# A change to a kernel

A Trainium2 kernel in raw Bass. Each change is traced through the code before it is run; then its result is given, and at the end why.

## The inputs

From the reference program:

~~~python
D_MODEL = 1024
BATCH = 1
SEQ = 256
DEPTH = 2
CHUNK = 64
NORM_EPS = 1e-6
A_HEAD_DIM = 64
A_WIDTH = D_MODEL // 2
A_HEADS = A_WIDTH // A_HEAD_DIM
A_DECAY_LORA = 64
A_ICLR_LORA = 64
A_VRES_LORA = 32
A_GATE_LORA = 128
A_GN_EPS = 64e-5
B_HEAD_DIM = 128
B_WIDTH = D_MODEL // 2
B_HEADS = B_WIDTH // B_HEAD_DIM
B_CONV = 4
EVEN_IN = 3 * A_WIDTH + 4 * B_WIDTH + 2 * B_HEADS
MIX_WIDTH = A_WIDTH + B_WIDTH
C_HEAD_DIM = 64
C_HEADS = D_MODEL // C_HEAD_DIM
C_WIDTH = C_HEADS * C_HEAD_DIM
C_WINDOW_CHUNKS = 8
C_MAX_REL = 256
D_FF = 4 * D_MODEL
PLE_DIM = 256
N_EVEN = (DEPTH + 1) // 2
N_ODD = DEPTH // 2
GRID_W = 64
CTX_LEN = 256
HEAD_DIM = 64
Q_BLOCK = 128
ROPE_THETA = 10000.0
EPS = 1e-6
MIX_HALF = D_MODEL // 2
NA_HEADS = MIX_HALF // HEAD_DIM
NA_WIN_R = 8
NA_WIN_C = 16
DA_VDIM = 2 * HEAD_DIM
DA_HEADS = MIX_HALF // DA_VDIM
GQA_Q_HEADS = MIX_HALF // HEAD_DIM
GQA_KV_HEADS = GQA_Q_HEADS // 4
HY_WIDTH = MIX_HALF
HY_EMB_DIM = 33
HY_FILTER_ORDER = 64
def setup_inputs(seed=0):
    out = dict(first_inputs(seed))
    for name, value in second_inputs(seed + 1).items():
        if name != "x":
            out[name + "_2"] = value
    return out
def setup_inputs(seed=0):
    import zlib
    import numpy as np
    out = dict(_drawn_inputs(seed))
    spreads = {}
    factors = {'rwkv_w1': 5.432,
     'rwkv_w2': 5.354,
     'rwkv_k_k': 3.618,
     'rwkv_ln_g': 2.963,
     'rwkv_ln_b': 6.437,
     'gdn_norm_g': 2.847,
     'attn_q_g': 8.0,
     'attn_k_g': 8.0,
     'ffn_conv_b_2': 8.0,
     'na_q_gain_2': 8.0,
     'na_k_gain_2': 8.0,
     'na_rpb_2': 200.0,
     'da_q_gain_2': 8.0,
     'da_k_gain_2': 8.0,
     'da_lambda_q1_2': 8.0,
     'da_lambda_k1_2': 6.979,
     'da_lambda_q2_2': 8.0,
     'da_lambda_k2_2': 8.0,
     'da_subln_gain_2': 6.721,
     'gqa_q_gain_2': 8.0,
     'gqa_k_gain_2': 8.0,
     'hy_conv_b_2': 5.446,
     'hy_freq_2': 8.0}
    for name, (base, spread) in spreads.items():
        noise = np.random.default_rng([zlib.crc32(name.encode()), seed]).standard_normal(out[name].shape)
        drawn = base * np.exp(spread * noise) if base else spread * noise
        out[name] = jnp.asarray(drawn.astype(out[name].dtype))
    for name, factor in factors.items():
        out[name] = (out[name] * factor).astype(out[name].dtype)
    return out
~~~

## The kernel

This version passes the check below. Parts that the changes do not touch are left out, as marked.

~~~python
from contextlib import ExitStack
import math
import numpy as np
import concourse.bass as bass
from concourse import mybir
ACT = mybir.ActivationFunctionType
ALU = mybir.AluOpType
AX = mybir.AxisListType
F32 = mybir.dt.float32
P = 128
D = 1024
KT = D // P
SEQ = 256
CH = 64
RING = 3
# ... lines 16 to 75 left out
    tt = np.arange(n)[:, None].astype(np.float64)
# ... lines 77 to 113 left out
    at, out = 0, {}
# ... lines 115 to 124 left out
    at, out = 0, {}
# ... lines 126 to 130 left out
CPLAN, NCOL = column_plan()
# ... lines 132 to 143 left out
    def one(self):
        self.n += self.by
        return self.by
    def wait_ge(self, sem, n):
        key = str(sem)
        if n > self.seen.get(key, 0):
            self.eng.wait_ge(sem, n)
            self.seen[key] = n
    def mark(self, *names):
        for name in names:
            self.marks[name] = (self.done, self.n)
def build(nc, T, out, counts):
    with ExitStack() as ctx:
        def sb(name, shape):
            return ctx.enter_context(nc.sbuf_tensor(name, shape, F32))
        def sem(name):
            return ctx.enter_context(nc.semaphore(name))
        tensor_done, scalar_done, vector_done = sem("tensor_done"), sem("scalar_done"), sem("vector_done")
# ... lines 162 to 172 left out
        X = sb("X", [P, 4, D])
        HT = sb("HT", [P, KT, 512])
# ... lines 175 to 181 left out
        ADR = sb("ADR", [P, 512])[:, :]
# ... lines 183 to 188 left out
        def C(name, i=0, n=1):
            a, _ = CPLAN[name]
            return CP[:, a + i:a + i + n]
# ... lines 192 to 195 left out
        class Arena:
            def __init__(self, at=0):
                self.at = at
            def take(self, *shape):
                n = int(np.prod(shape))
                v = arena[:, self.at:self.at + n]
                self.at += n
                assert self.at <= AR, (self.at, AR)
                names = "abc"[:len(shape)]
                if len(shape) > 1:
                    v = v.rearrange("p (" + " ".join(names) + ") -> p " + " ".join(names),
                                    **{names[i]: shape[i] for i in range(1, len(shape))})
                return v
        SM = small
# ... lines 210 to 216 stand in the diff
                return 0
            return marks[name][1]
        state = {"bank": 0, "last": [None] * 8, "w": 0}
        pe = Steps(nc.tensor, tensor_done, marks)
        act = Steps(nc.scalar, scalar_done, marks)
        dve = Steps(nc.vector, vector_done, marks)
        def open_bank(name, b=None):
            if b is None:
                b = state["bank"] % 8
                state["bank"] += 1
            if state["last"][b]:
                reader, n = marks.get("read " + state["last"][b], (scalar_done, 0))
                pe.wait_ge(reader, n)
            state["last"][b] = name
            banks[name] = b
            return PS[b]
        def full(e, name):
            e.wait_ge(tensor_done, at(name))
            return PS[banks.get(name, 0)]
        def weight(name):
            i = WAT[name]
            assert i == state["w"], (name, i, state["w"])
            pe.wait_ge(slot_loaded[i % RING], 16 * (i // RING + 1))
            state["w"] += 1
            return ring[:, i % RING, :]
        def mm(out_, lhsT, rhs, start, stop):
            return nc.tensor.matmul(out_, lhsT, rhs, start=start, stop=stop, skip_group_check=True)
        def weight_used(ins, name):
            ins.then_inc(tensor_done, pe.one())
            pe.mark("slot of " + name)
        def pe_feature_block(wname, label, tok=SEQ, kt=KT, tiles=4, act_of=None, m0=0, col=None, after=None):
            w = weight(wname)
            w = w[:, 0:kt * tiles * P].rearrange("p (k c) -> p k c", k=kt)
            per = 512 // tok
            act_of = act_of or (lambda k: HT[:, k, 0:tok])
            for m in range(tiles):
# ... lines 253 to 257 left out
                if m == tiles - 1:
# ... lines 259 to 263 left out
        def pe_token_blocks(wnames, kts, label, lhs, tiles=2):
            pss = []
# ... lines 266 to 281 left out
        def pe_seven(label, chunks, lhs, SA, TB, ready):
            pss = {}
            k0 = 0
            for n, (names, kt) in enumerate(chunks):
                hk, end = kt // 2, n == len(chunks) - 1
                w0, w1 = (weight(x)[:, 0:kt * 512].rearrange("p (k c) -> p k c", k=kt) for x in names)
                S, B = SA[n % len(SA)], TB
                pe.wait_ge(vector_done, at(ready(n)))
                left = {1: lambda k: lhs(k0 + k, 0), 2: lambda k: lhs(k0 + hk + k, 0), 3: lambda k: S[:, 3, k, :],
                        4: lambda k: lhs(k0 + hk + k, 1), 5: lambda k: S[:, 0, k, :], 6: lambda k: S[:, 1, k, :], 7: lambda k: S[:, 2, k, :]}
                right = {1: lambda k: w0[:, k, :], 2: lambda k: w0[:, hk + k, :], 3: lambda k: w1[:, hk + k, :],
                         4: lambda k: B[:, 3, k, :], 5: lambda k: B[:, 0, k, :], 6: lambda k: B[:, 1, k, :], 7: lambda k: B[:, 2, k, :]}
                for j in (1, 2, 5, 7, 6, 3, 4) if end else (1, 2, 3, 5, 7, 6, 4):
                    if n == 0:
                        pss[j] = open_bank(f"{label} m{j}")
                    if j in (3, 5, 6, 7):
                        pe.wait_ge(vector_done, at(f"{label} left{n}"))
                    if j > 3:
                        pe.wait_ge(vector_done, at(f"{label} right{n}.{j}"))
# ... lines 301 to 309 left out
        def dve_left_sums(label, n, a, S, bufs=2):
# ... lines 311 to 313 left out
            A11, A12, A21, A22 = a[:, 0:hk, 0:P], a[:, hk:, 0:P], a[:, 0:hk, P:SEQ], a[:, hk:, P:SEQ]
            S1, S2, S3, S4 = (S[:, i, 0:hk, :] for i in range(4))
            dve.wait_ge(vector_done, dve.n)
            tt(S1, A21, A22, ALU.add).then_inc(vector_done, dve.one())
            tt(S3, A11, A21, ALU.subtract).then_inc(vector_done, dve.one())
# ... lines 319 to 323 left out
        def dve_right_sums(label, n, names, kt, TB):
# ... lines 325 to 329 left out
            w0, w1 = (ring[:, WAT[x] % RING, 0:kt * 512].rearrange("p (k c) -> p k c", k=kt) for x in names)
# ... lines 331 to 338 left out
            dve.mark(f"{label} right{n}.6", f"summed {names[1]}")
            dve.wait_ge(vector_done, dve.n)
            tt(T4, T2, B21, ALU.subtract).then_inc(vector_done, dve.one())
            dve.mark(f"{label} right{n}.4", f"summed {names[0]}")
# ... lines 343 to 345 left out
        def dve_seven(label, U, ready):
# ... lines 347 to 373 left out
            dve.mark(f"read {label} m3", ready(0))
            add(X10, X10, full(dve, f"{label} m4")[:, :], ALU.subtract)
            dve.wait_ge(vector_done, dve.n)
            dve.mark(f"read {label} m4", ready(1))
        def pe_seven_rows(label, names, groups, S, T, act_of, n):
            w0, w1 = (weight(x).rearrange("p (k c) -> p k c", k=KT) for x in names)
            hk = KT // 2
            for q, ms in enumerate(groups):
                b = {c: open_bank(f"{label} {c}{q}") for c in "xzwy"}
                c0 = ms[0] * P
# ... lines 384 to 390 stand in the diff
                    if j in (5, 7, 6, 3):
                        pe.wait_ge(vector_done, at(f"{label} sum{q}.{j}"))
                    if j == 2:
                        pe.wait_ge(scalar_done, at(f"{label} m1 out{q}"))
                    if j == 3:
                        pe.wait_ge(scalar_done, at(f"{label} m5 out{q}"))
                    if j == 4:
                        pe.wait_ge(vector_done, at(f"{label} m7 used{q}"))
                    for i, m in enumerate(ms):
                        for k in range(hk):
                            last = mm(b[into[j]][:, i * n:(i + 1) * n], left[j](k, m), right[j](k), j in (1, 5, 7, 6) and i == 0 and k == 0, j in (2, 6, 3, 4) and k == hk - 1)
                    last.then_inc(tensor_done, pe.one())
                    pe.mark(f"{label} p{q}.{j}")
                    if j in (2, 4) and q == len(groups) - 1:
                        pe.mark(f"slot of {names[0 if j == 2 else 1]}")
                for c, j in (("x", 2), ("z", 3), ("w", 4), ("y", 6)):
                    marks[f"{label} {c}{q}"] = marks[f"{label} p{q}.{j}"]
        def dve_row_sums(label, q, names, cols, S, which, prev=None):
            w0, w1 = (ring[:, WAT[x] % RING, :].rearrange("p (k c) -> p k c", k=KT)[:, :, cols] for x in names)
            for x in names:
                dve.wait_ge(slot_loaded[WAT[x] % RING], 16 * (WAT[x] // RING + 1))
# ... lines 412 to 417 stand in the diff
                    if prev:
                        dve.wait_ge(tensor_done, at(f"{prev} p{q}.{j}"))
                    if j in (6, 3):
                        dve.wait_ge(vector_done, dve.n)
                    tt(d, a, b, op).then_inc(vector_done, dve.one())
                    dve.mark(f"{label} sum{q}.{j}")
            if which[-1] == 3:
                dve.mark(*(f"summed {x}" for x in names))
        def dve_token_sums(label, h0, h1, T):
            hk = KT // 2
            B11, B21, B12, B22 = h0[:, 0:hk], h0[:, hk:], h1[:, 0:hk], h1[:, hk:]
            tt(T[0], B12, B11, ALU.subtract).then_inc(vector_done, dve.one())
            tt(T[2], B22, B12, ALU.subtract).then_inc(vector_done, dve.one())
            dve.wait_ge(vector_done, dve.n)
            tt(T[1], B22, T[0], ALU.subtract).then_inc(vector_done, dve.one())
            dve.wait_ge(vector_done, dve.n)
            tt(T[3], B21, T[1], ALU.subtract).then_inc(vector_done, dve.one())
            dve.wait_ge(vector_done, dve.n)
        def act_seven_copy(label, q, j, dst):
            act.wait_ge(tensor_done, at(f"{label} p{q}.{j}"))
            activation(dst, PS[banks.get(f"{label} {'x' if j == 1 else 'z'}{q}", 0)][:, :], ACT.Copy).then_inc(scalar_done, act.one())
            act.mark(f"{label} m{j} out{q}")
        def dve_seven_q(label, q, M5):
            dve.wait_ge(scalar_done, at(f"{label} m5 out{q}"))
            dve.wait_ge(tensor_done, at(f"{label} p{q}.7"))
            tt(M5, M5, PS[banks.get(f"{label} w{q}", 0)][:, :], ALU.add).then_inc(vector_done, dve.one())
            dve.mark(f"{label} m7 used{q}")
        def dve_seven_u(label, q, M1):
            dve.wait_ge(scalar_done, at(f"{label} m1 out{q}"))
            tt(M1, M1, full(dve, f"{label} y{q}")[:, :], ALU.add).then_inc(vector_done, dve.one())
            dve.mark(f"read {label} y{q}")
            dve.wait_ge(vector_done, dve.n)
        def dve_seven_c(label, q, c, dst, U, view):
            tt(dst, view(U), view(full(dve, f"{label} {c}{q}")[:, :]), ALU.add).then_inc(vector_done, dve.one())
            dve.mark(f"read {label} {c}{q}")
        def dve_seven_gated(label, U, E, tiles, gate, ready):
# ... lines 454 to 456 left out
            def place(d, t, h):
                c = slice(h * 512, (h + 1) * 512)
                op(d, d, gate(tiles[t])[:, c], ALU.mult)
                op(X[:, tiles[t], c], X[:, tiles[t], c], d)
            dve.wait_ge(scalar_done, at(f"{label} m1 out"))
            op(E[:, 0, :], U, full(dve, f"{label} m2")[:, :])
# ... lines 463 to 485 left out
        def pe_turn(label, srcs):
            ps = open_bank(label)
            for i, s in enumerate(srcs):
                last = nc.tensor.transpose(ps[:, i * P:(i + 1) * P], s, K("ident"))
            last.then_inc(tensor_done, pe.one())
            pe.mark(label)
        def copy_out(e, label, dst, src=None):
            ps = full(e, label)
            s = ps[:, :] if src is None else src(ps)
            if e is act:
                nc.scalar.activation(dst, s, ACT.Copy).then_inc(e.done, e.one())
# ... lines 497 to 503 left out
        tt = nc.vector.tensor_tensor
        ts = nc.vector.tensor_scalar
        stt = nc.vector.scalar_tensor_tensor
# ... lines 507 to 509 left out
        def act_norm(label, tiles, junk):
            for t in tiles:
                act.wait_ge(vector_done, at(f"{label} x{t}"))
                activation(junk[:, t % 2, :], X[:, t, :], ACT.Square, accum_out=SS[:, t:t + 1]).then_inc(scalar_done, act.one())
                act.wait_ge(scalar_done, act.n)
                activation(RS[:, t:t + 1], SS[:, t:t + 1], ACT.Sqrt, bias=K("eps"), scale=1.0 / D).then_inc(scalar_done, act.one())
                act.mark(f"{label} rms{t}")
        def dve_norm(label, tiles, xn, scale, shift=None, finish=None):
            def turned(t):
                for h in range(2):
                    n = f"{label} turned {t}.{h}"
                    ps = full(dve, n)
                    dst = HT[:, 4 * h:4 * h + 4, t * P:(t + 1) * P]
                    tt(dst, ps[:, :].rearrange("p (k c) -> p k c", k=4), bc(scale(t)[:, 4 * h:4 * h + 4], [P, 4, P]),
                       ALU.mult).then_inc(vector_done, dve.one())
                    dve.mark("read " + n)
                    if shift:
                        dve.wait_ge(vector_done, dve.n)
                        tt(dst, dst, bc(shift(t)[:, 4 * h:4 * h + 4], [P, 4, P]), ALU.add).then_inc(vector_done, dve.one())
                dve.wait_ge(vector_done, dve.n)
                dve.mark(f"{label} ready {t}")
            n = len(tiles)
            for i in range(n + 2):
                if i < n:
                    t = tiles[i]
                    if finish:
                        finish(t)
                    dve.wait_ge(vector_done, dve.n)
                    dve.mark(f"{label} x{t}")
                if 1 <= i <= n:
                    t = tiles[i - 1]
                    dve.wait_ge(scalar_done, at(f"{label} rms{t}"))
                    nc.vector.reciprocal(RS[:, t:t + 1], RS[:, t:t + 1]).then_inc(vector_done, dve.one())
                    dve.wait_ge(vector_done, dve.n)
                    if i >= 3:
                        dve.wait_ge(tensor_done, at(f"{label} turned {tiles[i - 3]}.1"))
                    ts(xn[:, t % 2, :], X[:, t, :], RS[:, t:t + 1], None, ALU.mult).then_inc(vector_done, dve.one())
                    dve.wait_ge(vector_done, dve.n)
                    dve.mark(f"{label} xn {t}")
                if i >= 2:
                    turned(tiles[i - 2])
        def pe_norm(label, tiles, xn):
            for t in tiles:
                pe.wait_ge(vector_done, at(f"{label} xn {t}"))
                for h in range(2):
                    pe_turn(f"{label} turned {t}.{h}", [xn[:, t % 2, (4 * h + i) * P:(4 * h + i + 1) * P] for i in range(4)])
            pe.wait_ge(vector_done, at(f"{label} ready {tiles[-1]}"))
        def pe_turn_all(label, src, tiles, parts=8):
# ... lines 558 to 561 left out
            pe.wait_ge(scalar_done, at(label + " ready"))
        def act_turn_all(label, tiles):
            for t in tiles:
                for h in range(2):
                    n = f"{label} turned {t}.{h}"
                    ps = full(act, n)
                    activation(HT[:, 4 * h:4 * h + 4, t * P:(t + 1) * P], ps[:, :].rearrange("p (k c) -> p k c", k=4), ACT.Copy).then_inc(scalar_done, act.one())
# ... lines 569 to 571 left out
        def dve_head_norm(label, src, sq, gains):
# ... lines 573 to 579 left out
            for a, b, g in gains:
                stt(src[:, a:b], src[:, a:b], g, sq[:, a:b], ALU.mult, ALU.mult).then_inc(vector_done, dve.one())
            dve.wait_ge(vector_done, dve.n)
            dve.mark(label + " normed")
        def pe_head_norm(label, sq, n, which="head_ones"):
            pe.wait_ge(vector_done, at(label + " sq"))
            for i in range(n):
                ps = open_bank(f"{label} ss{i}")
                mm(ps[:, :], K(which), sq[:, i * 512:(i + 1) * 512], True, True).then_inc(tensor_done, pe.one())
                pe.mark(f"{label} ss{i}")
        def act_head_norm(label, sq, n, scale, eps="eps"):
            for i in range(n):
                ps = full(act, f"{label} ss{i}")
                activation(sq[:, i * 512:(i + 1) * 512], ps[:, :], ACT.Sqrt, bias=K(eps), scale=scale).then_inc(scalar_done, act.one())
# ... lines 594 to 636 left out
        def act_pairs(label, steps, PB):
            n = len(steps)
            for i in range(n + 3):
                if i < n:
                    u, st = steps[i], pair_stats(i)
                    np_ = len(u["parts"])
                    if i >= 3:
                        act.wait_ge(tensor_done, at(f"{label} turned{i - 3}"))
# ... lines 645 to 665 left out
        def dve_pairs(label, steps, PB, lam=None, sums=None, junk=None):
            n = len(steps)
            for i in range(n + 3):
                if i < n:
                    u, st = steps[i], pair_stats(i)
                    np_ = len(u["parts"])
                    for s in range(2):
                        ps = full(dve, f"{label} s{i}.{s}")
                        if u["added"]:
                            if i >= 3:
                                dve.wait_ge(tensor_done, at(f"{label} turned{i - 3}"))
# ... lines 677 to 686 left out
                if 1 <= i < n + 1:
# ... lines 688 to 693 left out
                    if u["lam"]:
                        stt(st[:, 12:12 + np_], st[:, 4:4 + np_], lam, st[:, 8 + np_:8 + 2 * np_], ALU.mult, ALU.mult).then_inc(vector_done, dve.one())
# ... lines 696 to 700 left out
                    else:
                        for s in range(2):
                            for p, (a, b) in enumerate(u["parts"]):
                                c = 8 + s * np_ + p
                                ts(PB[:, j % 3, s, a:b], PB[:, j % 3, s, a:b], st[:, c:c + 1], None, ALU.mult).then_inc(vector_done, dve.one())
# ... lines 706 to 713 left out
                if i >= 3 and steps[i - 3]["lam"]:
                    u, st = steps[i - 3], pair_stats(i - 3)
                    ps = full(dve, f"{label} o{i - 3}")
                    for p, (o, col) in enumerate(u["out"]):
                        ts(o, ps[:, p * P:(p + 1) * P], st[:, 8 + p:9 + p], None, ALU.mult).then_inc(vector_done, dve.one())
                    dve.mark(f"read {label} o{i - 3}")
                    dve.wait_ge(vector_done, dve.n)
                    for p, (o, col) in enumerate(u["out"]):
                        nc.vector.tensor_tensor_reduce(junk[:, p * P:(p + 1) * P], o, o, 1.0, 0.0, ALU.mult, ALU.add,
                                                       sums[:, col:col + 1]).then_inc(vector_done, dve.one())
        ar = Arena()
# ... lines 725 to 772 left out
        def cv(m):
# ... lines 774 to 784 left out
        def pe_lx(label, k, g, masked, XI):
            lab = f"{label} {k}.{g}"
            pe.wait_ge(vector_done, at(lab + " masked"))
            if k == 1:
                pe.wait_ge(scalar_done, at(f"read {label} first{g}"))
# ... lines 790 to 796 left out
        def pe_xlx(label, k, g, lx, XT):
            lab = f"{label} {k}.{g}"
# ... lines 799 to 823 left out
        def dve_grow(label, k, g, XI, XT):
            lab = f"{label} {k}.{g}"
# ... lines 826 to 857 left out
        def dve_mod(i):
            ps = full(dve, f"mod{i}")
            src = ps[:, 0:P].rearrange("p (m c) -> p m c", m=4)[:, :, 0:24].rearrange("p m (j s) -> p j m s", s=2)
            bias = C(f"bada{i}", 0, 48).rearrange("p (j m) -> p j m", m=4).unsqueeze(3).broadcast_to([P, 12, 4, 2])
# ... lines 862 to 1316 left out
        def dve_chunk_out(c):
            t, r = c // 2, slice(64 * (c % 2), 64 * (c % 2) + 64)
            if c < 3:
                ps = full(dve, f"ds{c}")
                wl = bc(WI[:, :, c * 64 + 63], [P, 4, 64])
                S3 = ST.rearrange("p (g c) -> p g c", g=4)
# ... lines 1323 to 1393 left out
        def dve_mix():
# ... lines 1395 to 1518 left out
            for t in range(2):
                s4 = slice(4 * t, 4 * t + 4)
# ... lines 1521 to 1611 left out
        def act_norm_root(label, inv):
            ps = full(act, f"{label} ss")
            activation(inv, ps[:, :], ACT.Sqrt, bias=K("eps"), scale=1.0 / 64).then_inc(scalar_done, act.one())
# ... lines 1615 to 1627 left out
        def dve_norm_apply(label, places):
            for c in range(4):
                ps = full(dve, f"{label} wide{c}")
                for dst, src, gain in places(c, ps):
                    stt(dst, dst, gain, src, ALU.mult, ALU.mult).then_inc(vector_done, dve.one())
# ... lines 1633 to 1651 left out
        def keep_and_square(label, dst, sq, view=None):
            ps = full(act, label)
            s = ps[:, :] if view is None else view(ps)
            activation(dst, s, ACT.Copy).then_inc(scalar_done, act.one())
            activation(sq, s, ACT.Square).then_inc(scalar_done, act.one())
            act.mark("read " + label)
        def dve_add(label, h, tiles, gate=None):
            for t in tiles:
                ps = full(dve, f"{label}{h}.{t}")
                dst = X[:, t, h * 512:(h + 1) * 512]
                if gate is None:
                    tt(dst, dst, ps[:, :], ALU.add).then_inc(vector_done, dve.one())
                else:
                    tt(junk512, ps[:, :], gate(t)[:, h * 512:(h + 1) * 512], ALU.mult).then_inc(vector_done, dve.one())
                    dve.wait_ge(vector_done, dve.n)
                    tt(dst, dst, junk512, ALU.add).then_inc(vector_done, dve.one())
                    dve.wait_ge(vector_done, dve.n)
                dve.mark(f"read {label}{h}.{t}")
        def pe_start():
            pe.wait_ge(loaded["first"], at("first in"))
        def act_start():
            act.wait_ge(loaded["first"], at("first in"))
            act.wait_ge(vector_done, at("ada zero"))
            activation(SCW[:, :, 22:24], C("c", 0, 16).rearrange("p (k s) -> p k s", s=2), ACT.Silu).then_inc(scalar_done, act.one())
            act.wait_ge(vector_done, at("kept ready"))
        def dve_start():
            dve.wait_ge(loaded["first"], at("first in"))
            nc.vector.memset(SCW, 0.0).then_inc(vector_done, dve.one())
            dve.mark("ada zero")
            for n in ("attn_q", "na_q", "da_q", "gqa_q"):
                ts(C(n), C(n), 0.125, None, ALU.mult).then_inc(vector_done, dve.one())
            ts(C("mu_keep", 0, 12), C("mu_keep", 0, 12), -1.0, 1.0, ALU.mult, ALU.add).then_inc(vector_done, dve.one())
            dve.mark("kept ready")
            ts(C("subln"), C("subln"), 1.0 - (0.8 - 0.6), None, ALU.mult).then_inc(vector_done, dve.one())
        def act_eout():
            for h in range(2):
                for t in range(2):
                    n = f"ymix turned {t}.{h}"
                    ps = full(act, n)
                    activation(HT[:, 4 * h:4 * h + 4, t * P:(t + 1) * P], k4(ps[:, :]), ACT.Copy).then_inc(scalar_done, act.one())
# ... lines 1692 to 1694 left out
        def pe_eout():
            ws, pss = [], []
            for h, (Y, src) in enumerate(((YA, "ya src"), (YB, "yb src"))):
# ... lines 1698 to 1700 left out
                for t in range(2):
                    pe.wait_ge(scalar_done, at(f"read ymix turned {t}.{h}"))
# ... lines 1703 to 1750 left out
        def act_mlp(i):
            act_norm(f"ffn{i}", [0, 1], M["junk"])
            for p in range(4):
                l = f"up{i}.{p}"
                if p:
                    act.wait_ge(vector_done, at(f"up{i}.{p - 1} joined"))
# ... lines 1757 to 1761 left out
            act.wait_ge(vector_done, at(f"up{i}.3 joined"))
# ... lines 1763 to 1768 left out
            for t in range(2):
                activation(M["junk"][:, t, :], M["PP"][:, t, :], ACT.Square, accum_out=SS[:, t:t + 1]).then_inc(scalar_done, act.one())
                act.wait_ge(scalar_done, act.n)
            activation(RS[:, 0:2], SS[:, 0:2], ACT.Sqrt, bias=K("eps"), scale=1.0 / D).then_inc(scalar_done, act.one())
            act.wait_ge(scalar_done, act.n)
            act.mark(f"pproj root{i}")
            for h in range(2):
                for t in range(2):
                    n = f"pgate{i}.{h}.{t}"
                    ps = full(act, n)
                    if h == 1:
                        act.wait_ge(vector_done, at(f"sg used{i}.{t}"))
                    activation(M["sg"][:, t, :], ps[:, :], ACT.Sigmoid).then_inc(scalar_done, act.one())
                    act.wait_ge(scalar_done, act.n)
                    act.mark("read " + n, f"sg{i}.{h}.{t}")
        def dve_mlp(i):
            mixed = "aout" if i else "eout"
# ... lines 1786 to 1789 left out
            for p in range(4):
# ... lines 1791 to 1805 left out
                stt(a[:, :, P:SEQ], a[:, :, P:SEQ], 0.0, a[:, :, P:SEQ], ALU.max, ALU.mult).then_inc(vector_done, dve.one())
                stt(b, b, 0.0, b, ALU.max, ALU.mult).then_inc(vector_done, dve.one())
# ... lines 1808 to 1810 left out
            dve.wait_ge(tensor_done, at(f"up{i} done"))
# ... lines 1812 to 1820 left out
            for t in range(2):
                stt(M["PP"][:, t, :], M["PP"][:, t, :], RS[:, t:t + 1], M["pg"], ALU.mult, ALU.mult).then_inc(vector_done, dve.one())
# ... lines 1823 to 1825 left out
        def dve_embed(i, h, t):
            dve.wait_ge(scalar_done, at(f"sg{i}.{h}.{t}"))
            c = slice(h * 512, (h + 1) * 512)
            tt(M["sg"][:, t, :], M["sg"][:, t, :], M["PP"][:, t, c], ALU.mult).then_inc(vector_done, dve.one())
            dve.wait_ge(vector_done, dve.n)
            tt(X[:, t, c], X[:, t, c], M["sg"][:, t, :], ALU.add).then_inc(vector_done, dve.one())
            if h == 0:
                dve.mark(f"sg used{i}.{t}")
        ar = Arena()
# ... lines 1835 to 1894 left out
        def dve_attn():
            dve_norm("mix1", [0, 1], XN3, lambda t: C("mix1", 0, 8), finish=lambda t: dve_embed(0, 1, t))
            for i, (n, Q) in enumerate((("q3", QB), ("k3", KB))):
                dve_norm_inverse(n, INV3[:, i, :])
                dve_norm_apply(n, lambda c, ps: [(Q.rearrange("p (a b) c -> p b a c", b=4)[:, c], two(ps[:, :]), C("attn_" + n[0]))])
            dve.wait_ge(loaded["rel"], at("rel"))
            dve_pairs("band", band_steps, PB3)
            dve_add("aout", 0, [0, 1])
        ar = Arena()
        GT_ = ar.take(2, 2, D)
        junk512 = ar.take(512)
        base2 = ar.at
        def pe_gate(i, s, j):
            pe.wait_ge(vector_done, at(f"diag{i}.{s}.{j}"))
            for h in range(2):
                ps = open_bank(f"gate{i}.{s}.{j}.{h}")
                mm(ps[:, :], K("ones"), DG[:, 4 * h:4 * h + 4, :], True, True).then_inc(tensor_done, pe.one())
                pe.mark(f"gate{i}.{s}.{j}.{h}")
        def act_gate(i, s, j):
            for h in range(2):
                copy_out(act, f"gate{i}.{s}.{j}.{h}", GT_[:, s, j, h * 512:(h + 1) * 512])
            act.mark(f"gate out{i}.{s}.{j}")
        def dve_gate(i, s, j, before=None):
            m = (2, 5)[j]
            if before:
                dve.wait_ge(tensor_done, at(f"gate{before}.1"))
            tt(DG, rows(K("ident"), 8), bc(MOD[:, i, 8 * m:8 * m + 8, s], [P, 8, P]), ALU.mult).then_inc(vector_done, dve.one())
            dve.wait_ge(vector_done, dve.n)
            dve.mark(f"diag{i}.{s}.{j}")
        def mod_scale(i, w):
            return lambda t: MOD[:, i, 8 * (3 * w + 1):8 * (3 * w + 1) + 8, t // 2]
        def mod_shift(i, w):
            return lambda t: MOD[:, i, 8 * 3 * w:8 * 3 * w + 8, t // 2]
        def gate_row(w):
            return lambda t: GT_[:, t // 2, w, :]
        def ffn_places():
# ... lines 1931 to 2009 stand in the diff
                for n, (names, kt) in enumerate(cdown_chunks(i, s)):
                    dve_left_sums(l, n, FH[:, 8 * n:8 * n + kt, s * SEQ:(s + 1) * SEQ], F["left"], 1)
                    dve_right_sums(l, n, names, kt, F["right"])
                dve_seven_gated(l, junk512, F["E"], [2 * s, 2 * s + 1], gate_row(1), lambda t: f"{l} out{t}")
        ar = Arena(base2)
        RC = ar.take(2, SEQ)
        QN, KN, VN = ar.take(4, 512), ar.take(4, 512), ar.take(4, 512)
        QD5, KD5, VD5 = ar.take(4, 512), ar.take(4, 512), ar.take(4, 512)
# ... lines 2018 to 2027 left out
        PTN = [HT.rearrange("p k c -> p (k c)"), arena[:, SQ5_AT:SQ5_AT + 4096]]
        PTN = [v.rearrange("p (s a c) -> p s a c", s=2, a=4) for v in PTN]
        XN5 = SQ5.rearrange("p a b -> p (a b)").rearrange("p (a b) -> p a b", a=2)
        JK5 = BM.rearrange("p a b c -> p (a b c)")[:, 0:2 * D].rearrange("p (a b) -> p a b", a=2)
# ... lines 2032 to 2034 left out
        for g in range(4):
            pt = PTN[g % 2]
            for c in range(3):
# ... lines 2038 to 2041 left out
                for s in range(2):
                    r = slice(64 * s, 64 * s + 64)
                    if c < 2:
                        u["scores"].append([(0, 512, QN[r, g, c * P:(c + 1) * P], KN[r, g, :])])
                        u["table"][s].append((0, SEQ, BM[:, c, 2 * g + s, :]))
                    else:
                        u["scores"].append([(i * SEQ, (i + 1) * SEQ, QN[r, g, (2 + i) * P:(3 + i) * P], KN[r, g, SEQ:512]) for i in range(2)])
# ... lines 2049 to 2080 left out
        def pe_even():
# ... lines 2082 to 2114 left out
            pe.wait_ge(loaded["bias"], at("bm loaded"))
            pe_pairs("even", even_steps, PB5)
            w = weight("wout0").rearrange("p (k c) -> p k c", k=KT)
            pss = [open_bank(f"wout0.{t}") for t in range(4)]
# ... lines 2119 to 2126 left out
            for t in range(4):
                pe.wait_ge(scalar_done, at(f"read yd turned {t}"))
# ... lines 2129 to 2136 left out
        def act_even():
# ... lines 2138 to 2164 left out
            act.wait_ge(vector_done, at("subln sums"))
            ss = SM[:, 152:168]
            activation(ss, ss, ACT.Sqrt, bias=K("eps"), scale=1.0 / P).then_inc(scalar_done, act.one())
            act.mark("subln root")
            for t in range(4):
                n = f"yd turned {t}"
                ps = full(act, n)
                activation(KN[:, :, t * P:(t + 1) * P], k4(ps[:, :]), ACT.Identity, scale=C("subln")).then_inc(scalar_done, act.one())
                act.mark("read " + n)
        def dve_even():
            dve_norm("mod e", [0, 1, 2, 3], XN5, mod_scale(0, 0), mod_shift(0, 0),
                     finish=lambda t: dve_embed(1, 1, t) if t < 2 else dve.wait_ge(loaded["ctx"], at("ctx in")))
# ... lines 2177 to 2185 left out
            tt(LAMR[:, 0:2], C("lam", 0, 2), C("lam", 2, 2), ALU.mult).then_inc(vector_done, dve.one())
# ... lines 2187 to 2201 left out
            ts(LAMR[:, 4:5], LAMR[:, 4:5], -(0.8 - 0.6), None, ALU.add).then_inc(vector_done, dve.one())
# ... lines 2203 to 2212 left out
            dve.wait_ge(scalar_done, at("gate out0.1.1"))
            dve_add("wout", 0, [0, 1, 2, 3], gate_row(0))
        ar = Arena(base2)
# ... lines 2216 to 2250 left out
        def pe_odd():
# ... lines 2252 to 2311 left out
            pe.wait_ge(vector_done, at("taps ready"))
# ... lines 2313 to 2335 left out
        def act_odd():
# ... lines 2337 to 2343 left out
            act.wait_ge(vector_done, at("ur zero"))
# ... lines 2345 to 2374 left out
        def copy_out2(e, label, dst, m):
            ps = full(e, label)
            nc.scalar.activation(dst, ps[0:m, :], ACT.Copy).then_inc(e.done, e.one())
# ... lines 2378 to 2489 left out
        def _(sp):
            e = Steps(sp, stored, marks)
            first = Steps(sp, loaded["first"], marks, by=16)
# ... lines 2493 to 2505 left out
        def _(pool):
# ... lines 2507 to 2554 left out
        def _(tensor):
# ... lines 2556 to 2562 left out
        def _(scalar):
# ... lines 2564 to 2569 left out
        def _(vector):
# ... lines 2571 to 2582 left out
def lay_out(a):
# ... lines 2584 to 2590 left out
    def cols(prefix, w, at=0):
# ... lines 2592 to 2599 left out
    up = np.zeros((P, 1536), np.float32)
# ... lines 2601 to 2660 left out
    for name, (at, n) in CPLAN.items():
# ... lines 2662 to 2674 left out
def kernel(**inputs):
# ... lines 2676 to 2679 left out
    for _ in range(2):
        nc = bacc.Bacc("TRN2", target_bir_lowering=False, num_devices=1)
        T = {k[3:]: nc.dram_tensor(k, v.shape, F32, kind="ExternalInput").ap() for k, v in arrays.items()}
# ... lines 2683 to 2687 left out
~~~

## The check

Each version is built for the chip and then run in the instruction-level simulator with its race detector on. The run must end, and the outputs must be finite and agree with the reference within bounds. A version can fail by a data race, a semaphore race, a deadlock, NaN or inf, wrong values, a read of memory that it has not written, or a refusal by the build. The simulator fills memory that was never written with NaN and refuses most reads of bytes that still belong to an earlier tile. The race detector takes semaphore waits and drains, with what follows from them, as order. Queue order serves between TensorE's matmuls and transposes, except in the row-tile case below; on another engine it does not order a compute instruction's write after an earlier compute instruction's read, whatever the distance. It also counts as data races, when nothing orders them, two engines on one PSUM bank and 32-partition quadrant, reads included; two matmuls from different row tiles of one tiling mode into one bank and quadrant; and two Pool instructions in which different Q7 cores both read or both write the same 16 partitions, the cores being counted from each operand's start partition. A wait on an engine's compute instruction covers its earlier compute instructions. Most reads of SBUF or PSUM bytes last written under another tensor's name are refused, padding included.

## Change 1, to the kernel above

~~~diff
--- before.py
+++ after.py
@@ -210,7 +210,7 @@
         block = ctx.enter_context(nc.Block())
         PLAN = weight_plan()
         WAT = {name: i for i, (name, _) in enumerate(PLAN)}
-        SUMMED = {name for name, _ in PLAN if name.startswith(("down", "up", "cdown"))}
+        SUMMED = {name for name, _ in PLAN if name.startswith(("down", "up", "cdown")) or name.startswith("cup") and not name.endswith(".0")}
         def at(name):
             if name not in marks:
                 unknown.add(name)
@@ -384,7 +384,8 @@
                 into = {1: "x", 5: "z", 7: "w", 2: "x", 6: "y", 3: "z", 4: "w"}
                 left = {1: lambda k, m: w0[:, k, m * P:m * P + P], 2: lambda k, m: w0[:, hk + k, m * P:m * P + P],
                         4: lambda k, m: w1[:, hk + k, m * P:m * P + P],
-                        **{j: lambda k, m, s=S[q][i]: s[:, k, m * P - c0:m * P - c0 + P] for j, i in ((5, 0), (6, 1), (7, 2), (3, 3))}}
+                        **{j: lambda k, m, s=S[q][i]: s[:, k, m * P - c0:m * P - c0 + P] for j, i in ((5, 0), (6, 1), (3, 3))},
+                        7: lambda k, m, s=S[q][2]: w1[:, k, m * P:m * P + P] if s is None else s[:, k, m * P - c0:m * P - c0 + P]}
                 right = {1: lambda k: act_of(k, 0), 2: lambda k: act_of(hk + k, 0), 3: lambda k: act_of(hk + k, 1),
                          **{j: lambda k, t=T[i]: t[:, k, :] for j, i in ((5, 0), (6, 1), (7, 2), (4, 3))}}
                 for j in (1, 5, 7, 2, 6, 3, 4):
@@ -412,6 +413,7 @@
             hk = KT // 2
             A11, A12, A21, A22 = w0[:, 0:hk], w0[:, hk:], w1[:, 0:hk], w1[:, hk:]
             S1, S2, S3, S4 = S[q]
+            S3 = A21 if S3 is None else S3
             for j, d, a, b, op in ((5, S1, A21, A22, ALU.add), (7, S3, A11, A21, ALU.subtract),
                                    (6, S2, S1, A11, ALU.subtract), (3, S4, A12, S2, ALU.subtract)):
                 if j in which:
@@ -1931,79 +1933,168 @@
             ar = Arena(base2)
             H = ar.take(22, 512)
             d = Arena(ar.at)
-            return {"H": H, "xn": ar.take(2, D), "junk": ar.take(2, D), "raw": ar.take(2, 2, 260), "cv": ar.take(2, 512),
-                    "g": ar.take(2, 512), "right": d.take(4, 4, 512), "left": d.take(4, 4, P), "E": d.take(2, 512)}
+            f = Arena(ar.at)
+            T34 = f.take(2, 1024)
+            S124 = f.take(3, 2048)
+            return {"H": H, "xn": ar.take(2, D), "junk": ar.take(2, D), "right": d.take(4, 4, 512), "left": d.take(4, 4, P), "E": d.take(2, 512),
+                    "T": [GT_[:, 0, 0, :], GT_[:, 1, 0, :], T34[:, 0, :], T34[:, 1, :]], "S": S124, "GV": f.take(8, 258), "cv": f.take(1024)}
         F = ffn_places()
         FH = F["H"]
+        cup_groups = [[(0, 1), (2, 3)], [(0, 1, 2, 3)]]
+        def cup_pair(i, p):
+            return [f"cup{i}.{2 * p + 1}", f"cup{i}.{2 * p + 2}"]
+        def cup_sums(i):
+            if i == 0:
+                v = [[F["S"][:, j, q * 1024:(q + 1) * 1024].rearrange("p (k c) -> p k c", k=4) for j in range(3)] for q in range(2)]
+            else:
+                v = [[F["S"][:, j, :].rearrange("p (k c) -> p k c", k=4) for j in range(3)]]
+            return [[s1, s2, None, s4] for s1, s2, s4 in v]
+        def cup_tokens(i):
+            return [t[:, 0:(1024, 512)[i]].rearrange("p (k c) -> p k c", k=4) for t in F["T"]]
+        def cup_outputs(i, p, q):
+            a, b = 2 * p + 1, 2 * p + 2
+            return (2 * a + q, 2 * b + q) if i == 0 else (2 * a, 2 * a + 1, 2 * b, 2 * b + 1)
+        def cup_raw(i, j):
+            g = F["GV"]
+            return g[:, 4 * j:4 * j + 4, :].rearrange("p (s g) c -> p s g c", s=2) if i == 0 else g[:, 2 * j:2 * j + 2, :].rearrange("p (s g) c -> p s g c", s=1)
+        def cup_block(i, half, t):
+            if i == 0:
+                return F["GV"][:, 4 * half + 2 * t:4 * half + 2 * t + 2, 1:1 + SEQ]
+            return F["GV"][:, 4 * half:4 * half + 4, 1 + t * P:1 + (t + 1) * P]
+        def cup_view(i):
+            n = 2 if i == 0 else 4
+            return lambda ap: ap.rearrange("p (a c) -> p a c", a=n)
+        def cup_cv(i, j):
+            n = 512 if i == 0 else 256
+            return F["cv"][:, j * n:(j + 1) * n].rearrange("p (s c) -> p s c", s=2 - i)
+        def pe_turn_tile(label, t, xn):
+            pe.wait_ge(vector_done, at(f"{label} xn {t}"))
+            for h in range(2):
+                pe_turn(f"{label} turned {t}.{h}", [xn[:, t % 2, (4 * h + i) * P:(4 * h + i + 1) * P] for i in range(4)])
+        def weight_of(norm, label, tiles, xn, name):
+            norm(label, tiles, xn)
+            return weight(name).rearrange("p (k c) -> p k c", k=KT)
+        CM1, CM5 = ADR, junk512
         def cdown_chunks(i, s):
             return [([f"cdown{i}.{s}.{h}.{n}" for h in range(2)], (8, 8, 6)[n]) for n in range(3)]
         def pe_ffn(i, S):
-            tiles = list(range(2 * S))
-            pe_norm(f"cffn{i}", tiles, F["xn"])
-            for n in range(11):
-                w = weight(f"cup{i}.{n}").rearrange("p (k c) -> p k c", k=KT)
-                for j in range(2):
-                    for gv in range(2):
-                        lab = f"{'gv'[gv]}up{i}.{2 * n + j}"
-                        ps = open_bank(lab)
-                        m = 2 * j + gv
-                        for k in range(KT):
-                            last = mm(ps[:, 0:S * SEQ], w[:, k, m * P:(m + 1) * P], HT[:, k, 0:S * SEQ], k == 0, k == KT - 1)
+            w = weight_of(pe_norm, f"cffn{i}", [0, 1], F["xn"], f"cup{i}.0")
+            labs = [f"{'gv'[m % 2]}up{i}.{m // 2}" for m in range(4)]
+            pss = []
+            for s in range(S):
+                for m in range(4):
+                    if s == 0:
+                        pss.append(open_bank(labs[m]))
+                    if S == 2 and s == 0 and m == 2:
+                        for t in (2, 3):
+                            pe_turn_tile(f"cffn{i}", t, F["xn"])
+                    if s == 1 and m == 0:
+                        pe.wait_ge(vector_done, at(f"cffn{i} ready 3"))
+                    for k in range(KT):
+                        last = mm(pss[m][:, s * SEQ:(s + 1) * SEQ], w[:, k, m * P:(m + 1) * P], HT[:, k, s * SEQ:(s + 1) * SEQ], k == 0, k == KT - 1)
+                    if s == S - 1:
                         last.then_inc(tensor_done, pe.one())
-                        pe.mark(lab)
-                pe.mark(f"slot of cup{i}.{n}")
+                        pe.mark(labs[m])
+            pe.mark(f"slot of cup{i}.0")
+            n = S * P
+            for p in range(5):
+                pe_seven_rows(f"cup{i} {p}", cup_pair(i, p), cup_groups[i], cup_sums(i), cup_tokens(i),
+                              lambda k, t: HT[:, k, t * n:(t + 1) * n], n)
+            pe.wait_ge(vector_done, at(f"chidden{i}"))
             for s in range(S):
                 pe_seven(f"cdown{i}.{s}", cdown_chunks(i, s), lambda k, t: FH[:, k, s * SEQ + t * P:s * SEQ + (t + 1) * P], [F["left"]], F["right"],
                          lambda n: f"chidden{i}")
         def act_ffn(i, S):
             act_norm(f"cffn{i}", list(range(2 * S)), F["junk"] if i == 0 else Arena(base2).take(2, D))
-            for m in range(22):
-                b = m % 2
+            def silu(m, j):
+                act.wait_ge(vector_done, at(f"cv{i}.{m}"))
+                c = cup_cv(i, j)
+                activation(c, c, ACT.Silu, bias=C(f"fconv_b{i}", m)).then_inc(scalar_done, act.one())
+                act.mark(f"sg{i}.{m}")
+            act.wait_ge(vector_done, at(f"raw zero{i}"))
+            for m in range(2):
                 ps = full(act, f"gup{i}.{m}")
-                act.wait_ge(vector_done, at(f"raw ready{i}.{m}"))
-                for s in range(S):
-                    activation(F["raw"][:, b, s, 1:1 + SEQ], ps[:, s * SEQ:(s + 1) * SEQ], ACT.Copy).then_inc(scalar_done, act.one())
-                act.wait_ge(scalar_done, act.n)
+                activation(cup_raw(i, m)[:, :, 0, 1:1 + SEQ], ps[:, 0:S * SEQ].rearrange("p (s c) -> p s c", s=S), ACT.Copy).then_inc(scalar_done, act.one())
                 act.mark(f"read gup{i}.{m}", f"raw{i}.{m}")
-                act.wait_ge(vector_done, at(f"cv{i}.{m}"))
-                if m >= 2:
-                    act.wait_ge(vector_done, at(f"h{i}.{m - 2}"))
-                activation(F["g"][:, b, 0:S * SEQ], F["cv"][:, b, 0:S * SEQ], ACT.Silu, bias=C(f"fconv_b{i}", m)).then_inc(scalar_done, act.one())
-                act.wait_ge(scalar_done, act.n)
-                act.mark(f"sg{i}.{m}")
+            todo = [(0, 0), (1, 1)]
+            joined = None
+            for p in range(5):
+                l = f"cup{i} {p}"
+                for q in range(len(cup_groups[i])):
+                    if joined:
+                        act.wait_ge(vector_done, at(joined))
+                    act_seven_copy(l, q, 1, CM1)
+                    for x in todo[:len(todo) // 2]:
+                        silu(*x)
+                    act_seven_copy(l, q, 5, CM5)
+                    for x in todo[len(todo) // 2:]:
+                        silu(*x)
+                    act.wait_ge(vector_done, at(f"h{i}.{todo[-1][0]}"))
+                    ps = full(act, f"{l} x{q}")
+                    activation(cup_block(i, 0, 0), cup_view(i)(ps[:, :]), ACT.Copy).then_inc(scalar_done, act.one())
+                    act.mark(f"read {l} x{q}", f"{l} first{q}")
+                    todo = [(m, j) for j, m in enumerate(cup_outputs(i, p, q))]
+                    joined = f"{l} joined{q}"
+            for x in todo:
+                silu(*x)
             for s in range(S):
                 act_seven(f"cdown{i}.{s}", junk512)
         def dve_ffn(i, S):
-            tiles = list(range(2 * S))
             mixed = "oout" if i else "wout"
-            dve_norm(f"cffn{i}", tiles, F["xn"], mod_scale(i, 1), mod_shift(i, 1), finish=lambda t: dve_add(mixed, 1, [t], gate_row(0)))
-            nc.vector.memset(F["raw"], 0.0).then_inc(vector_done, dve.one())
-            dve.wait_ge(vector_done, dve.n)
-            dve.mark(f"raw ready{i}.0", f"raw ready{i}.1")
-            def conv(m):
-                b = m % 2
+            for s in range(S):
+                dve_norm(f"cffn{i}", [2 * s, 2 * s + 1], F["xn"], mod_scale(i, 1), mod_shift(i, 1), finish=lambda t: dve_add(mixed, 1, [t], gate_row(0)))
+                if s == 0:
+                    nc.vector.memset(F["GV"], 0.0).then_inc(vector_done, dve.one())
+                    dve.wait_ge(vector_done, dve.n)
+                    dve.mark(f"raw zero{i}")
+            def conv(m, j):
+                c, raw = cup_cv(i, j), cup_raw(i, j)[:, :, 0, :]
+                ts(c, raw[:, :, 0:SEQ], C(f"fconv_w{i}", m), None, ALU.mult).then_inc(vector_done, dve.one())
+                for x in (1, 2):
+                    dve.wait_ge(vector_done, dve.n)
+                    stt(c, raw[:, :, x:x + SEQ], C(f"fconv_w{i}", 22 * x + m), c, ALU.mult, ALU.add).then_inc(vector_done, dve.one())
+                dve.mark(f"cv{i}.{m}")
+            def gate(m, j, v):
+                dve.wait_ge(scalar_done, at(f"sg{i}.{m}"))
+                tt(FH[:, m, 0:S * SEQ].rearrange("p (s c) -> p s c", s=S), cup_cv(i, j), v, ALU.mult).then_inc(vector_done, dve.one())
+                dve.mark(f"h{i}.{m}")
+            def groups():
+                return [(p, q) for p in range(5) for q in range(len(cup_groups[i]))]
+            def sums(g, which):
+                if g < len(groups()):
+                    p, q = groups()[g]
+                    ms = cup_groups[i][q]
+                    dve_row_sums(f"cup{i} {p}", q, cup_pair(i, p), slice(ms[0] * P, ms[-1] * P + P), cup_sums(i), which,
+                                 prev=f"cup{i} {p - 1}" if p else None)
+            n = S * P
+            dve_token_sums(f"cup{i}", HT[:, :, 0:n], HT[:, :, n:2 * n], cup_tokens(i))
+            sums(0, (5, 7))
+            sums(0, (6, 3))
+            for m in range(2):
                 dve.wait_ge(scalar_done, at(f"raw{i}.{m}"))
-                if m >= 2:
-                    dve.wait_ge(scalar_done, at(f"sg{i}.{m - 2}"))
-                c = F["cv"][:, b, 0:S * SEQ].rearrange("p (s c) -> p s c", s=S)
-                raw = F["raw"][:, b, 0:S, :]
-                ts(c, raw[:, :, 0:SEQ], C(f"fconv_w{i}", m), None, ALU.mult).then_inc(vector_done, dve.one())
+                conv(m, m)
+            for m in range(2):
+                ps = full(dve, f"vup{i}.{m}")
+                gate(m, m, ps[:, 0:S * SEQ].rearrange("p (s c) -> p s c", s=S))
+                dve.mark(f"read vup{i}.{m}")
+            for g, (p, q) in enumerate(groups()):
+                l, v = f"cup{i} {p}", cup_view(i)
+                dve_seven_q(l, q, CM5)
+                dve_seven_u(l, q, CM1)
+                dve_seven_c(l, q, "z", cup_block(i, 0, 1), CM1, v)
+                sums(g + 1, (5, 7))
+                dve_seven_c(l, q, "w", cup_block(i, 1, 0), CM1, v)
+                tt(cup_block(i, 1, 1), v(CM1), v(CM5), ALU.add).then_inc(vector_done, dve.one())
+                dve.mark(f"{l} joined{q}")
+                sums(g + 1, (6, 3))
                 dve.wait_ge(vector_done, dve.n)
-                stt(c, raw[:, :, 1:1 + SEQ], C(f"fconv_w{i}", 22 + m), c, ALU.mult, ALU.add).then_inc(vector_done, dve.one())
-                dve.wait_ge(vector_done, dve.n)
-                stt(c, raw[:, :, 2:2 + SEQ], C(f"fconv_w{i}", 44 + m), c, ALU.mult, ALU.add).then_inc(vector_done, dve.one())
-                dve.wait_ge(vector_done, dve.n)
-                dve.mark(f"cv{i}.{m}", f"raw ready{i}.{m + 2}")
-            def gate(m):
-                b = m % 2
-                dve.wait_ge(scalar_done, at(f"sg{i}.{m}"))
-                ps = full(dve, f"vup{i}.{m}")
-                tt(FH[:, m, 0:S * SEQ], F["g"][:, b, 0:S * SEQ], ps[:, 0:S * SEQ], ALU.mult).then_inc(vector_done, dve.one())
-                dve.wait_ge(vector_done, dve.n)
-                dve.mark(f"read vup{i}.{m}", f"h{i}.{m}")
-            for m in range(22):
-                conv(m)
-                gate(m)
+                dve.wait_ge(scalar_done, at(f"{l} first{q}"))
+                ms = list(enumerate(cup_outputs(i, p, q)))
+                for j, m in ms:
+                    conv(m, j)
+                for j, m in ms:
+                    gate(m, j, cup_raw(i, j)[:, :, 1, 1:1 + SEQ])
+            dve.wait_ge(vector_done, dve.n)
             dve.mark(f"chidden{i}")
             for s in range(S):
                 l = f"cdown{i}.{s}"
~~~

### Trace

1. The diff, hunk by hunk.
- `SUMMED` gains every `cup` weight except the `.0` ones. This touches the loader's choice of what to wait for before refilling a ring slot.
- In `pe_seven_rows`, `left[7]` reads `w1[:, k, ...]` (rows 0 to hk of the second slot) when S3 is `None`.
- In `dve_row_sums`, `S3 = A21 if S3 is None else S3` moves the j=7 sum into the ring slot itself.
- `ffn_places` drops `raw`, `cv`, `g` in the old form. It adds T (two rows of GT_ and T34), S124, GV and a 1024-wide cv. New helpers give groups, sums, tokens and views.
- `pe_ffn` runs weight 0 plainly and five pairs through the seven products.
- `act_ffn` and `dve_ffn` are rewritten around CM1 = ADR, CM5 = junk512, GV and cv.

2. Ring slots. RING is 3. `cup.0`, `cup.1` and `cup.2` fill three consecutive slots, so the first pair can load beside weight 0. For the next pair, its first weight takes the third slot and its second takes the slot of the current first weight, freed at product j=2 of the last group. `sums(g + 1, (5, 7))` comes after `dve_seven_q`, `dve_seven_u` and the z read of product 3, which is after j=2 in the order 1, 5, 7, 2, 6, 3, 4. The loads therefore do not depend on a later DVE instruction. `summed` is marked with which = (6, 3), before PE's last use of the pair. The loader's own lines are left out. No cycle shows here.

3. Space and overlap. f and xn start at the same column. T34 takes 0 to 2048 (over xn), S124 2048 to 8192 (over junk in its first half), GV 8 * 258 = 2064 columns to 10256, cv to 11280. The old d arena reached 8192 + 2048 + 1024 = 11264, so the new peak is 16 columns higher, 64 bytes per partition. AR is left out, as are the other users of the arena, so the total cannot be formed. T34 is written by `dve_token_sums` after `full` on every turned bank, so PE has read xn. S124 is written after the `rms` waits, so ScalarE has finished with junk.

4. Split norm at S = 2. DVE norms tiles 0 and 1, clears GV, then norms 2 and 3. PE opens four banks for weight 0, using banks for m = 0, 1, then m = 2, then the four turned banks, then m = 3: eight in all, none reused within the stretch. PE reads HT columns 0:256 while DVE writes 256:512, which are disjoint. s = 1 waits for `ready 3`. This holds. The second start= on the same bank covers only columns 256:512 with its group closed for 0:256, so clearing bits loses nothing.

5. Does CM1 or CM5 get overwritten early? ScalarE waits `joined` before the next m1 copy. `joined` is marked after the `tt` that reads v(CM1) and v(CM5), and the later wait covers earlier reads. In the first group CM5 = junk512 was last read by `dve_add`, which precedes `xn` and the PE products. Closed.

6. GV and cv reuse. Gates of group g read `cup_raw(...)[:, :, 1, ...]`, and group g+1 writes GV in `dve_seven_c(l, q, "z", ...)`. Between them `dve_seven_u` ends with `dve.wait_ge(vector_done, dve.n)`, which covers the gates. ScalarE writes block (0, 0) after waiting `h{i}` of the last output, which follows all convs and gates of that group. cv is rewritten by conv after another `dve.wait_ge(vector_done, dve.n)`. These close.

7. Values. With i=0, q=0, p=0: ms = (0, 1), outputs 2, 4 for q=0 and 3, 5 for q=1. Group columns 0:256 and 256:512 hold (g, v) of one output each, and `cup_block(0, half, t)` places weight half and token half. `cup_raw` then reads j's four rows as s by g/v. The indices agree.

8. The sum in place. Take `sums(0, (5, 7))` at i = 0, q = 0. S[q] is [s1, s2, None, s4], so S3 becomes A21 = `w1[:, 0:hk]`, columns 0:256 of one slot. The loop runs j=5: `tt(S1, A21, A22, add)`, reading A21. Then j=7: `tt(A21, A11, A21, subtract)`, writing A21. Value-wise nothing later needs the old A21: j=6 uses S1 and A11, j=3 uses A12 and S2, and PE reads `w1[:, k]` only for product 7, after `sum{q}.7`.

9. Is there a wait between the j=5 read and the j=7 write? The only waits in the body are `if prev: dve.wait_ge(tensor_done, ...)` and `if j in (6, 3): dve.wait_ge(vector_done, dve.n)`. j is 7, so no wait on vector_done is issued; prev is None at p=0. For p ≥ 1 the tensor wait names the previous pair's product 7, which says nothing of the current j=5 sum. `dve.mark` emits nothing. The check does not take VectorE queue order as ordering a write after an earlier read. The Trainium skill's VectorE page says the per-op drain is a start gap and not a visibility fence. Before the change S3 was a separate buffer, so j=5 and j=7 shared only reads and needed no wait. Now they share bytes as read and write with nothing between. The j=7 instruction's own in-place read and write match element for element and are no trouble.

10. Other orderings of A21. q=1 uses columns 256:512, disjoint from q=0. The DMA that loaded the slot is awaited through `slot_loaded`. The later wait before j=6 comes after the j=7 issue and cannot order it after j=5.

11. Weighing. The pair in step 9 occurs in every group of both layers, whatever the schedule: S1's read of A21 and S3's write of A21 on VectorE, unordered. Values would likely come out right. The 64-byte growth is only a possible concern on unseen lines. The forecast is a data race reported at the first `sums(0, (5, 7))`.

Verdict before the run: it fails with a data race (chance of passing: 6 in 100).

### Result

The version deadlocked.

~~~text
DeadlockException: Deadlock detected!
simulate(): machine quiescent with 11 timeline(s) still parked — deadlock:
  Core 0: PE waits for DVE, DVE waits for ACT, ACT waits for PE.
  Core 0: PE is stuck at I-4709 (EventSemaphore, just before kernel.py:243): vector_done (Sem102) is 975 and must be >= 976. DVE I-9841 (TensorTensor, kernel.py:2059) would add 1, but DVE is stuck at it; 617 more instructions would add to it.
  Core 0: DVE is stuck at I-9841 (TensorTensor, kernel.py:2059): scalar_done (Sem101) is 424 and must be >= 426. ACT I-7658 (Activation, kernel.py:440) would add 1, but ACT is stuck at it; 165 more instructions would add to it.
  Core 0: ACT is stuck at I-7658 (Activation, kernel.py:440): tensor_done (Sem100) is 598 and must be >= 599. PE I-4717 (Matmult, kernel.py:243) would add 1, but comes 8 instructions after I-4709, where PE is stuck; 267 more instructions would add to it.
  Core 0: PL is stuck at I-395 (EventSemaphore, just before kernel.py:2601): tensor_done (Sem1
~~~

## Trying a fix

At S = 2, the eight banks of step 4 run g0, v0, g1, four turned, v1. The first group's `z` therefore reuses v0's bank, and `open_bank` makes PE wait for `read vup0.0`: vector_done 976, added by `gate(0)` at I-9841. That gate needs `sg0.0`, scalar_done 426. ACT, at 424, first has the m1 copy (425), which needs tensor_done 599 from I-4717, the eighth matmul of product 1, behind PE's wait. The new placing of `silu(0, 0)` after `act_seven_copy` closes the cycle. It has to precede the first m1 copy; `silu(1, 1)` may stay, since v1's bank returns only as the second group's `y`. Step 9's unordered read and write of A21 is mended too, with a wait only where the sum is in place.

~~~diff
--- before.py
+++ after.py
@@ -420,5 +420,5 @@
                     if prev:
                         dve.wait_ge(tensor_done, at(f"{prev} p{q}.{j}"))
-                    if j in (6, 3):
+                    if j in (6, 3) or d is A21:
                         dve.wait_ge(vector_done, dve.n)
                     tt(d, a, b, op).then_inc(vector_done, dve.one())
@@ -2017,5 +2017,6 @@
                 activation(cup_raw(i, m)[:, :, 0, 1:1 + SEQ], ps[:, 0:S * SEQ].rearrange("p (s c) -> p s c", s=S), ACT.Copy).then_inc(scalar_done, act.one())
                 act.mark(f"read gup{i}.{m}", f"raw{i}.{m}")
-            todo = [(0, 0), (1, 1)]
+            silu(0, 0)
+            todo = [(1, 1)]
             joined = None
             for p in range(5):
~~~

`silu(0, 0)` needs only `cv`, whose convolution and earlier sums do not wait for the first group, so `gate(0)` frees the bank. With one entry left, `todo[:0]` is empty, `silu(1, 1)` follows the m5 copy and the wait for `h{i}.1` stands. No space or instruction that counts is added. The A21 wait names increments already issued, so it cannot deadlock. The risk is a later fault hidden by the deadlock, chiefly on left-out lines. Chance of passing: 82 in 100.

The patched version passed the check.

The run confirms that the deadlock is gone, though the patched version was not run on a chip. Moving `silu(0, 0)` ahead cures the cycle and gives up its place behind the first m1 copy, in layer 1 too, where no cycle stood. The A21 wait was not tested alone. The failing run had already passed that pair in `sums(0, (5, 7))` without naming a race. By the check's stated rule, queue order on VectorE does not order a write after an earlier read, and the wait supplies that order.

## Why change 1 failed

A wait on a reused bank is safe only if its old reader can finish without the new user. The rule comes from the code's own semaphore waits. Before the change, ScalarE issued each `silu` straight after that tile's raw copy and waited on no later matmul. These waits can never be met, so a chip would hang too; the Trainium skill's page on debugging hangs names unsatisfiable waits as a cause.

The trace in hindsight. Step 4 counted "eight in all, none reused within the stretch" and stopped one call short of `open_bank(f"{label} {c}{q}") for c in "xzwy"`. Step 6 noted the `h{i}` wait but never walked the first group's ScalarE order: m1 copy, silu, m5 copy, silu. Setting that order beside `gate` and `read vup{i}.{m}` closes the cycle from printed lines. No step asked who must finish before product 1 of pair 0.

Steps 9 and 11 forecast a data race from the in-place S3. The read of A21 by j=5 and its write by j=7 are indeed printed with no wait between them, and by the check's stated rule VectorE queue order does not order them. The run got past the first such pair and stopped on the deadlock without reporting a race. The patched version adds a wait there. Step 9 also leaned on a skill warning about reads after writes, whereas this pair is a write after a read.

Step 3's 16 columns are right, but its "first half" is not: junk has 2048 columns, the first third of the 6144 of S124.

To carry over. When a change puts new PSUM-bank users behind a rotating allocator, assign banks past the wrap, then list what the old reader waits for. If that reader needs another engine whose in-order queue first waits on the new bank user, the kernel deadlocks.
